# A change to a kernel

A Trainium2 kernel in Tile. Each change is traced through the code before it is run; then its result is given, and at the end why.

## The inputs

From the reference program:

~~~python
D_MODEL = 1024
BATCH = 1
SEQ = 256
DEPTH = 2
N_MIXERS = 2
HEAD_SIZE = 64
N_HEADS = D_MODEL // HEAD_SIZE
DECAY_LORA = 64
ICLR_LORA = 64
GATE_LORA = 160
GN_EPS = 64e-5
LRU_WIDTH = D_MODEL
LRU_BLOCK = 256
LRU_BLOCKS = LRU_WIDTH // LRU_BLOCK
CONV_WIDTH = 4
LRU_C = 8.0
D_FF = 7 * D_MODEL // 2
N_EXPERTS = 8
TOP_K = 2
NORM_EPS = 1e-6
N_RWKV = (DEPTH + 1) // 2
N_LRU = DEPTH // 2
N_DENSE = (DEPTH + 1) // 2
N_MOE = DEPTH // 2
kernel_name = 'hybrid_rwkv7_rglru_moe_adaln'
_drawn_inputs = setup_inputs
def setup_inputs(seed: int = 0) -> dict:
    key = jax.random.key(seed)
    counter = [0]
    def nxt():
        counter[0] += 1
        return jax.random.fold_in(key, counter[0])
    def nrm(shape, scale):
        return jax.random.normal(nxt(), shape, jnp.float32) * scale
    def unif(shape, lo, hi):
        return jax.random.uniform(nxt(), shape, jnp.float32, lo, hi)
    D, F, E, W = D_MODEL, D_FF, N_EXPERTS, LRU_WIDTH
    NR, NL, ND, NM = N_RWKV, N_LRU, N_DENSE, N_MOE
    u = unif((NL, W), 0.9, 0.999)
    a_base = u ** (1.0 / LRU_C)
    lam = jnp.log(a_base) - jnp.log1p(-a_base)
    return {
        'x': nrm((BATCH, SEQ, D), 1.0),
        'c': nrm((BATCH, D), 1.0),
        'ada_w': nrm((DEPTH, D, 6 * D), 0.1 * D ** -0.5),
        'ada_b': nrm((DEPTH, 6 * D), 0.01),
        'norm_g': 1.0 + nrm((DEPTH, 2, D), 0.05),
        'final_g': 1.0 + nrm((D,), 0.05),
        'rwkv_mu': unif((NR, 6, D), 0.0, 1.0),
        'rwkv_w_rkv': nrm((NR, 3, D, D), D ** -0.5),
        'rwkv_w_o': nrm((NR, D, D), D ** -0.5),
        'rwkv_w0': unif((NR, D), -6.0, -1.0),
        'rwkv_w1': nrm((NR, D, DECAY_LORA), 0.1 * D ** -0.5),
        'rwkv_w2': nrm((NR, DECAY_LORA, D), 0.1 * DECAY_LORA ** -0.5),
        'rwkv_a0': nrm((NR, D), 0.1),
        'rwkv_a1': nrm((NR, D, ICLR_LORA), D ** -0.5),
        'rwkv_a2': nrm((NR, ICLR_LORA, D), 0.1 * ICLR_LORA ** -0.5),
        'rwkv_g1': nrm((NR, D, GATE_LORA), D ** -0.5),
        'rwkv_g2': nrm((NR, GATE_LORA, D), GATE_LORA ** -0.5),
        'rwkv_k_k': 0.85 + nrm((NR, D), 0.05),
        'rwkv_k_a': 1.0 + nrm((NR, D), 0.05),
        'rwkv_r_k': nrm((NR, N_HEADS, HEAD_SIZE), 0.1),
        'rwkv_gn_w': 1.0 + nrm((NR, D), 0.05),
        'rwkv_gn_b': nrm((NR, D), 0.01),
        'lru_w_in': nrm((NL, D, 2 * W), D ** -0.5),
        'lru_conv_w': nrm((NL, CONV_WIDTH, W), CONV_WIDTH ** -0.5),
        'lru_conv_b': nrm((NL, W), 0.01),
        'lru_w_gates': nrm((NL, LRU_BLOCKS, LRU_BLOCK, 2 * LRU_BLOCK), LRU_BLOCK ** -0.5),
        'lru_b_gates': nrm((NL, LRU_BLOCKS, 2 * LRU_BLOCK), 0.01),
        'lru_lam': lam,
        'lru_w_out': nrm((NL, W, D), W ** -0.5),
        'ffn_w_gu': nrm((ND, D, 2 * F), D ** -0.5),
        'ffn_w_d': nrm((ND, F, D), F ** -0.5),
        'moe_w_router': nrm((NM, D, E), D ** -0.5),
        'moe_b_router': nrm((NM, E), 0.01),
        'moe_w_gu': nrm((NM, E, D, 2 * F), D ** -0.5),
        'moe_w_d': nrm((NM, E, F, D), F ** -0.5),
    }
def setup_inputs(seed=0):
    import zlib
    import numpy as np
    out = dict(_drawn_inputs(seed))
    spreads = {}
    factors = {'rwkv_w1': 8.0,
     'rwkv_w2': 8.0,
     'rwkv_gn_b': 2.911,
     'lru_b_gates': 24.279,
     'moe_b_router': 3.216}
    for name, (base, spread) in spreads.items():
        noise = np.random.default_rng([zlib.crc32(name.encode()), seed]).standard_normal(out[name].shape)
        drawn = base * np.exp(spread * noise) if base else spread * noise
        out[name] = __import__('jax').numpy.asarray(drawn.astype(out[name].dtype))
    for name, factor in factors.items():
        out[name] = (out[name] * factor).astype(out[name].dtype)
    return out
~~~

## The kernel

This version passes the check below. Parts that the changes do not touch are left out, as marked.

~~~python
import math
from contextlib import ExitStack
import concourse.bass as bass
import concourse.tile as tile
from concourse import mybir
F32 = mybir.dt.float32
F32R = mybir.dt.float32r
BF16 = mybir.dt.bfloat16
I32 = mybir.dt.int32
AF = mybir.ActivationFunctionType
ALU = mybir.AluOpType
AX = mybir.AxisListType
PSUM = bass.MemoryType.PSUM
P = 128
D = 1024
T = 256
KT = D // P
# ... lines 18 to 21 left out
E = 8
# ... lines 23 to 26 left out
_VECS = (
    [f"b{l}{q}" for l in range(2) for q in range(6)] + ["ng00", "ng01", "ng10", "ng11"]
    + [f"mu{i}" for i in range(6)] + ["w0", "a0", "k_k", "k_a", "r_k", "cw0", "cw1", "cw2", "cw3", "cb", "lam"]
)
VC = {n: 8 * i for i, n in enumerate(_VECS)}
# ... lines 32 to 37 stand in the diff
    CC[_n] = _o
    _o += _w
NCST = _o
def order(tc, ins, first):
    tc.add_manual_dep(ins.ins, first.ins.name, mybir.DependencyInfo(mybir.DependencyClass.NoSync, mybir.DependencyReason.DATA),
                      reason="issue order")
class InOrder:
    def __init__(self, tc, eng):
        self.tc, self.eng, self.on = tc, eng, False
# ... lines 47 to 52 left out
class Stream:
    def __init__(self, tc, ring, sp, rcols, pcols, ahead):
        self.tc, self.nc, self.ring, self.sp = tc, tc.nc, ring, sp
        self.rcols, self.pcols, self.ahead = rcols, pcols, ahead
        self.items = []
        self.emitted = self.used = self.tiles = self.rpos = self.spos = 0
        self.out = {}
        self.behind = self.split = None
    def add(self, ap, ncols, hook=None, whole=False, cut=False):
        o = 0
        while o < ncols:
            w = min(self.rcols, ncols - o)
            if hook is not None or whole:
                self.items.append(("hook" if hook else "whole", ap, o, w, hook))
            else:
                for q in range(0, w, self.pcols):
                    self.items.append(("cut" if cut else "piece", ap, o, w, q))
            o += w
    def raw(self):
        t = self.ring[self.rpos % len(self.ring)].tile([P, self.rcols], F32, tag="raw", name=f"rw{self.tiles}")
        self.tiles += 1
        self.rpos += 1
        return t
    def grow(self, pool, at=0):
# ... lines 77 to 82 left out
    def fill(self):
        seen = sum(1 for t in self.items[self.used:self.emitted] if t[0] != "hook")
        while self.emitted < len(self.items) and seen <= self.ahead:
            seen += self.items[self.emitted][0] != "hook"
            self._emit(self.emitted)
            self.emitted += 1
    def _emit(self, k):
        nc = self.nc
        kind, ap, o, w, x = self.items[k]
        if kind in ("hook", "whole"):
            rt = self.raw()
            nc.sync.dma_start(rt[:, :w], ap[:, o:o + w])
            self.out[k] = x(rt, o, w) if kind == "hook" else rt
            return
        n = min(self.pcols, w - x)
        if x == 0:
            self.cur = self.raw()
            if kind == "piece":
                nc.sync.dma_start(self.cur[:, :w], ap[:, o:o + w])
        src = self.cur[:, x:x + n]
        if kind == "cut":
            nc.sync.dma_start(src, ap[:, o + x:o + x + n])
        sp = self.sp[self.spos % len(self.sp)]
        wh, wl = (sp.tile([P, self.pcols], F32R, tag=t, name=f"{t}{k}") for t in ("wh", "wl"))
        self.spos += 1
        a = nc.scalar.copy(wh[:, :n], src)
        b = nc.vector.tensor_tensor(wl[:, :n], src, wh[:, :n].bitcast(F32), ALU.subtract)
# ... lines 110 to 112 left out
        self.split = (a, b)
        self.out[k] = (wh, wl)
    def next(self):
        while True:
            k = self.used
            self.used += 1
            seen = sum(1 for t in self.items[k + 1:self.emitted] if t[0] != "hook")
            while self.emitted < len(self.items) and (self.emitted <= k or seen < self.ahead):
                if self.emitted > k and self.items[self.emitted][0] != "hook":
                    seen += 1
                self._emit(self.emitted)
                self.emitted += 1
            r = self.out.pop(k)
# ... lines 126 to 143 stand in the diff
def overflow(tc, io, raw, mod, hh, hl, posm, msk, cmb, xt, gt2, iota, ident):
    nc = tc.nc
    V, S, TE = nc.vector, nc.scalar, nc.tensor
    with ExitStack() as ox:
        op = ox.enter_context(tc.tile_pool(name="ovf", bufs=1))
# ... lines 149 to 151 left out
        with tc.For_i(0, E, 1) as e:
# ... lines 153 to 157 left out
            for q, src in enumerate((posm, msk, cmb)):
                V.tensor_tensor(tmp, src, oh[:, None, :].broadcast_to([P, 2, E]), ALU.mult)
# ... lines 160 to 169 left out
            for k in range(KT):
                ps = pg.tile([P, P], F32, tag="t", name=f"ogp{k}")
                n = 0
                for src in (hh, hl):
                    for i in range(2):
                        TE.matmul(ps, src[:, i, k * P:(k + 1) * P].bitcast(F32), Pm[:, i, :], start=n == 0, stop=n == 3)
                        n += 1
                S.activation(xT[:, k, :], ps, AF.Identity, bias=mod(1, 3, k), scale=mod(1, 4, k))
            dn = [pg.tile([P, 512], F32, tag=f"dn{n}", name=f"odn{n}") for n in range(2)]
            for j in range(NJ):
                gu = []
                for z in range(2):
                    w = raw.tile([P, 4096], F32, tag="raw", name=f"ow{j}{z}")
# ... lines 183 to 186 left out
                    gu.append(ps)
# ... lines 188 to 194 left out
                S.copy(hT, ps)
                w = raw.tile([P, 4096], F32, tag="raw", name=f"owd{j}")
# ... lines 197 to 201 left out
            for n in range(2):
                y = op.tile([P, 512], F32, tag="oy", name=f"oy{n}")
                V.tensor_tensor(y, dn[n], gt2[:, n * 512:(n + 1) * 512], ALU.mult)
                for i in range(2):
                    ps = pg.tile([P, 512], F32, tag="t", name=f"osc{n}{i}")
                    TE.matmul(ps, PT[:, i, :], y, start=True, stop=True)
                    a_ = xt[:, i, n * 512:(n + 1) * 512]
                    V.scalar_tensor_tensor(a_, ps, col[:, 2, i:i + 1], a_, ALU.mult, ALU.add)
def kernel_body(tc, io, out, dbg=None):
# ... lines 211 to 213 left out
    V, S, TE = (InOrder(tc, g) for g in (nc.vector, nc.scalar, nc.tensor))
    def mm(o, l, r, start, stop):
        TE.matmul(o, l, r, start=start, stop=stop)
    def mm3(o, lh, ll, rh, rl, start, stop):
        mm(o, lh, rh, start, False)
        mm(o, lh, rl, False, False)
        mm(o, ll, rh, False, stop)
# ... lines 221 to 224 left out
    with ctx:
        cp = ctx.enter_context(tc.tile_pool(name="cp", bufs=1))
        vec = cp.tile([P, NV], F32, name="vec")
        x_src = io["x"].rearrange("(i p) d -> p i d", p=P)
        def vc(n, j):
            return vec[:, VC[n] + j:VC[n] + j + 1]
# ... lines 231 to 239 left out
        eps_n = cp.tile([P, 1], F32, name="eps_n")
# ... lines 241 to 252 left out
        def mod(l, seg, ct=None):
            m = l * 6 + seg
            return mods[:, m, :] if ct is None else mods[:, m, ct:ct + 1]
        def ada_cols(rt, l, seg, c0, n, behind=None):
            dst = mod(l, seg)
            for z in range(n):
                src = rt[:, z * D:(z + 1) * D]
                ins = V.scalar_tensor_tensor(src, src, 1.0, condr, ALU.mult, ALU.mult, accum_out=dst[:, c0 + z:c0 + z + 1])
                if behind is not None:
                    order(tc, ins, behind[1])
            cs = slice(c0, c0 + n)
            col = lambda nm: vec[:, VC[nm] + c0:VC[nm] + c0 + n]
            V.scalar_tensor_tensor(dst[:, cs], dst[:, cs], 0.0 if seg in (0, 3) else 1.0, col(f"b{l}{seg}"), ALU.add, ALU.add)
            if seg in (1, 4):
                V.tensor_tensor(dst[:, cs], dst[:, cs], col(f"ng{l}{seg // 4}"), ALU.mult)
        def ada(st, l, seg):
            st.add(io["ada"][l, seg], KT * D, lambda rt, o, w: ada_cols(rt, l, seg, o // D, w // D, st.behind))
        def rows(cols, dst, pool, psp, ptag, nm, dtag="diag", dbufs=1, pbufs=None):
            for half in range(2):
                dg = pool.tile([P, 512], F32, tag=dtag, name=f"dg{nm}{half}", bufs=dbufs)
                V.tensor_tensor(dg.rearrange("p (a b) -> p a b", a=4), ident[:, None, :].broadcast_to([P, 4, P]),
                                cols[:, half * 4:half * 4 + 4, None].broadcast_to([P, 4, P]), ALU.mult)
                ps = psp.tile([P, 512], F32, tag=ptag, name=f"rw{nm}{half}", bufs=pbufs)
                mm(ps, ones, dg, True, True)
                S.copy(dst[:, half * 512:(half + 1) * 512], ps)
        def rstd(pool, src, junk, nm):
            ss = pool.tile([P, 1], F32, tag="ssq", name="ssq" + nm)
            S.activation(junk, src, AF.Square, accum_out=ss)
            S.activation(ss, ss, AF.Sqrt, bias=eps_n, scale=1.0 / D)
            V.reciprocal(ss, ss)
            return ss
        def rstd_halves(ssh):
            rs = ssh[:, 0:1]
            V.tensor_tensor(rs, rs, ssh[:, 1:2], ALU.add)
            S.activation(rs, rs, AF.Sqrt, bias=eps_n, scale=1.0 / D)
            V.reciprocal(rs, rs)
            return rs
        def preload(func):
            return tc.keep_in_program_order(nc.scalar.activation(warm, eps_n, func))
        def add_half(pool, nm, i, n, ps, gtr, ssh, bufs=None):
            sl = slice(n * 512, (n + 1) * 512)
            tmp = pool.tile([P, 512], F32, tag="rtmp", name=f"rt{nm}{n}{i}", bufs=bufs)
            a = V.tensor_tensor(tmp, ps, gtr[:, sl], ALU.mult)
            V.tensor_tensor(xt[:, i, sl], xt[:, i, sl], tmp, ALU.add)
            return a, S.activation(tmp, xt[:, i, sl], AF.Square, accum_out=ssh[:, n:n + 1])
        def norm_t(pool, psp, ptag, nm, i, ssh):
            xn = pool.tile([P, D], F32, tag="xn", name=f"xn{nm}{i}")
            rs = rstd_halves(ssh)
            S.activation(xn[:, 0:512], xt[:, i, 0:512], AF.Copy, scale=rs)
            V.tensor_scalar(xn[:, 512:D], xt[:, i, 512:D], rs, None, ALU.mult)
            pss = []
            for c2 in range(2):
# ... lines 305 to 308 left out
                pss.append(ps)
            return pss
        def norm_m(pool, nm, i, pss, xh, xl, l, seg):
            tk = slice(i * P, (i + 1) * P)
            for c2, ps in enumerate(pss):
                h = [pool.tile([P, 2, P], F32, tag=f"hsp{z}", name=f"hsp{nm}{i}{c2}{z}", bufs=2) for z in range(2)]
                for z in range(2):
                    ct = c2 * 4 + 2 * z
                    V.tensor_scalar(h[0][:, z, :], ps[:, 2 * z, :], mod(l, seg + 1, ct), mod(l, seg, ct), ALU.mult, ALU.add)
                    S.activation(h[1][:, z, :], ps[:, 2 * z + 1, :], AF.Identity, bias=mod(l, seg, ct + 1),
                                 scale=mod(l, seg + 1, ct + 1))
                for z in range(2):
                    cs = slice(c2 * 4 + z, c2 * 4 + 4, 2)
                    a = S.copy(xh[:, cs, tk], h[z])
                    b = V.tensor_tensor(xl[:, cs, tk], h[z], xh[:, cs, tk].bitcast(F32), ALU.subtract)
            return a, b
        xpool = ctx.enter_context(tc.tile_pool(name="xp", bufs=1, side="right"))
        hp = ctx.enter_context(tc.tile_pool(name="xhl", bufs=1, side="right"))
        xt = xpool.tile([P, 2, D], F32, name="xt")
        wkr = ExitStack()
        raw = wkr.enter_context(tc.tile_pool(name="rawA", bufs=4, side="right"))
        psx = ExitStack()
        pa = psx.enter_context(tc.tile_pool(name="psA", bufs=2, space=PSUM))
# ... lines 332 to 334 left out
        psv = sv.enter_context(tc.tile_pool(name="slv", bufs=1, side="right"))
        r2 = ExitStack()
        p2 = r2.enter_context(tc.tile_pool(name="wk2", bufs=2, side="right"))
        rk = ExitStack()
        pk = rk.enter_context(tc.tile_pool(name="wkk", bufs=2, side="right"))
        r3 = ExitStack()
        p3 = r3.enter_context(tc.tile_pool(name="wk3", bufs=1, side="right"))
        r4 = ExitStack()
# ... lines 343 to 372 stand in the diff
        nc.sync.dma_start(xt, x_src)
        q.load(2)
        V.on = S.on = TE.on = True
        preload(AF.Silu)
        S.activation(condr, condr, AF.Silu)
# ... lines 378 to 380 left out
        Lw = p4.tile([P, KT, 288], F32, name="Lw")
# ... lines 382 to 384 left out
        wa2 = pk.tile([P, D], F32, name="wa2", bufs=1)
        Lm = p4.tile([P, KT, 288], F32, name="Lm")
        for j, o, w in ((3, 0, 64), (4, 64, 64), (5, 128, 160)):
            m = VC[f"mu{j}"]
            G.tensor_tensor(Lm[:, :, o:o + w], Lw[:, :, o:o + w], vec[:, m:m + 8, None].broadcast_to([P, KT, w]), ALU.mult)
# ... lines 390 to 404 stand in the diff
                ct = 2 * c2 + z
                for i in range(2):
                    TE.transpose(ps[:, z, i * P:(i + 1) * P], xn0[i][:, ct * P:(ct + 1) * P], ident)
            xnT.append(ps)
        kh = hp.tile([P, KT, T], F32R, tag="xh", name="kh")
        kl = hp.tile([P, KT, T], F32R, tag="xl", name="kl")
        rm = psv.tile([P, KT, T], F32, tag="s0", name="rm")
        def mixf(dst, j, ct):
            V.scalar_tensor_tensor(dst, xx[:, ct, :], vc(f"mu{j}", ct), hT[:, ct, 1:], ALU.mult, ALU.add)
        def mixsplit(j, nm, xh, xl, ct):
            tmp = pk.tile([P, T], F32, tag="mtmp", name=f"mt{nm}{ct}")
            mixf(tmp, j, ct)
            S.copy(xh[:, ct, :], tmp)
            V.tensor_tensor(xl[:, ct, :], tmp, xh[:, ct, :].bitcast(F32), ALU.subtract)
        lp = [pa.tile([P, 288], F32, tag="big", name=f"lp{i}") for i in range(2)]
# ... lines 420 to 424 left out
        def low_rank(z):
            for ct in (2 * z, 2 * z + 1):
                for i in range(2):
                    mm(lp[i], hT[:, ct, 1 + i * P:1 + (i + 1) * P], Lw[:, ct, :], ct == 0, False)
                for i in range(2):
                    mm(lp[i], xx[:, ct, i * P:(i + 1) * P], Lm[:, ct, :], False, ct == KT - 1)
        for z in range(4):
            if z > 0:
                ada_step(1, z)
                shifted(z - 1)
                low_rank(z - 1)
            ada_step(0, z)
            for ct in (2 * z, 2 * z + 1):
                S.activation(hT[:, ct, 1:], xnT[z][:, ct % 2, :], AF.Identity, bias=mod(0, 0, ct), scale=mod(0, 1, ct))
# ... lines 439 to 443 left out
        z1 = p4.tile([P, 8], F32, name="z1")
        z2 = p4.tile([P, 8], F32, name="z2")
        z3 = p4.tile([P, 8], F32, name="z3")
        lam = vec[:, VC["lam"]:VC["lam"] + 8]
        S.activation(z1, lam, AF.Abs)
        S.activation(z1, z1, AF.Exp, scale=-1.0)
# ... lines 450 to 454 left out
        V.reciprocal(z2, z2)
# ... lines 456 to 460 left out
        V.tensor_scalar(s2, s2, 2.0, None, ALU.mult)
        bgh = vec[:, VC["bg"]:VC["bg"] + 16]
        V.tensor_scalar(bgh, bgh, 0.5, None, ALU.mult)
        dump("hT", hT)
        psr = {}
# ... lines 466 to 472 stand in the diff
        r_mm(0)
        low_rank(3)
        hs = [p4.tile([P, 288], F32, name=f"hs{i}") for i in range(2)]
        sg1 = pl.tile([P, T], F32, name="sg1")
        sg2 = pl.tile([32, T], F32, name="sg2")
        psw = pa.tile([P, T], F32, tag="tp", name="psw", bufs=1)
        psg = pa.tile([P, 2, T], F32, tag="ss", name="psg", bufs=1)
        for i in range(2):
            tk = slice(i * P, (i + 1) * P)
            S.copy(hs[i], lp[i])
# ... lines 483 to 486 left out
        S.copy(hid[64:128, 1, :], psw[64:128, :])
        S.activation(sg1, psg[:, 0, :], AF.Tanh, scale=0.5)
        S.activation(sg2, psg[0:32, 1, :], AF.Tanh, scale=0.5)
# ... lines 490 to 500 left out
        pma = pm_x.enter_context(tc.tile_pool(name="wka", bufs=1))
        AR = pma.tile([P, KT, 2, 4, 64], F32, name="AR")
        def pair(ct, c, p0=0, p1=P):
            x = 2 * (c % 2)
            return AR[p0:p1, ct, c // 2, x:x + 2, :].rearrange("p x t -> p (x t)")
        G.memset(AR.rearrange("p k i x t -> p (k i) x t")[:, :, 1:3, 0], 1.0)
        kk0 = psv.tile([P, KT, T], F32, tag="s1", name="kk0")
        kp = p2.tile([P, KT, T], F32, name="kp", bufs=1)
        rT = p2.tile([P, KT, T], F32, name="rT", bufs=1)
        BKa = p2.tile([P, KT, 2, 4, 64], F32, name="BKa", bufs=1)
        scl = pma.tile([P, KT, 4], F32, name="scl")
        c4 = lambda ap: ap.rearrange("p (c t) -> p c t", c=4)
        ij = lambda ap: ap.rearrange("p (i j t) -> p i j t", i=2, j=2)
        def two(tl, c2, x):
# ... lines 515 to 525 stand in the diff
            mm(pwa.rearrange("p a t -> p (a t)"), wa2[:, ct * P:(ct + 1) * P], hid.rearrange("p a t -> p (a t)"), True, True)
            sg = pk.tile([P, T], F32, tag="sg", name=f"sg{ct}")
# ... lines 528 to 533 stand in the diff
            dec[ct] = th, cs
        def decays(ct):
            th, cs = dec.pop(ct)
            Ei = pk.tile([P, T], F32, tag="Ei", name=f"Ei{ct}")
            S.activation(Ei, cs, AF.Exp, scale=KAPPA)
            S.activation(kp[:, ct, :], th, AF.Identity, scale=hw0[:, 2, ct:ct + 1], bias=hw0[:, 3, ct:ct + 1])
            S.activation(AR[:, ct, :, outer, :], ij(cs), AF.Exp, scale=-KAPPA)
            S.activation(AR[:, ct, :, inner, 1:64], ij(cs)[:, :, :, 0:63], AF.Exp, scale=-KAPPA)
            S.activation(scl[:, ct, :], c4(cs)[:, :, 63], AF.Exp, scale=-KAPPA)
            V.scalar_tensor_tensor(BKa[:, ct, :, inner, :].rearrange("p i x t -> p i (x t)"),
                                   th.rearrange("p (i a) -> p i a", i=2), 1.0, Ei.rearrange("p (i a) -> p i a", i=2), ALU.add, ALU.mult)
            V.tensor_tensor(BKa[:, ct, :, outer, :], ij(kp[:, ct, :]), ij(Ei), ALU.mult)
        mt = {}
        def mix_k(ct):
            mt[ct] = pk.tile([P, T], F32, tag="mtmp", name=f"mtk{ct}")
            mixf(mt[ct], 1, ct)
            S.copy(kh[:, ct, :], mt[ct])
        def mix_k2(ct):
            V.tensor_tensor(kl[:, ct, :], mt[ct], kh[:, ct, :].bitcast(F32), ALU.subtract)
            mixf(vm[:, ct, :], 2, ct)
# ... lines 554 to 580 stand in the diff
            c2, z = divmod(ct, 2)
            if z == 0:
                psk[c2] = pa.tile([P, 2, T], F32, tag="kr", name=f"psk{c2}")
            ps = psk[c2][:, z, :]
            wh, wl = wk_.pop(ct)
            for k in range(KT):
                mm3(ps, wh[:, k * P:(k + 1) * P], wl[:, k * P:(k + 1) * P], kh[:, k, :], kl[:, k, :], k == 0, k == KT - 1)
        def k_out(ct):
            ps = psk[ct // 2][:, ct % 2, :]
            S.activation(kk0[:, ct, :], ps, AF.Copy, scale=vc("k_k", ct))
            sqs[ct] = pk.tile([P, T], F32, tag="sq", name=f"sq{ct}")
            S.activation(sqs[ct], kk0[:, ct, :], AF.Square)
        def k_norm(ct):
            mm(ss, ind[:, ct, :], sqs[ct], ct == 0, ct == KT - 1)
        def k_outs(c2):
            ps = psk[c2]
# ... lines 597 to 613 stand in the diff
            G.memset(UV(c)[64:128] if c % 2 == 0 else UV(c)[0:64], 0.0)
        pv, vts = {}, {}
        def v_mm(n, k):
            if k == 0:
# ... lines 618 to 624 stand in the diff
                for i in range(2):
                    v8 = pv[i].rearrange("p (h v) -> p h v", h=8)
# ... lines 627 to 640 stand in the diff
        BKt = pm.tile([P, KT, 4, 128], F32, name="BKt")
        MT = pm.tile([P, H, 4, 128], F32, name="MT")
        bons = p2.tile([32, T], F32, name="bons", bufs=1)
        bonT = pm.tile([P, 2, H], F32, name="bonT")
        bon = pa.tile([32, T], F32, tag="ss", name="bon", bufs=1)
        KO, RO = (64, 0), (0, 64)
        def bkc(ct, c, p0=0, p1=P):
            return BKa[p0:p1, ct, c // 2, 2 * (c % 2):2 * (c % 2) + 2, :].rearrange("p j t -> p (j t)")
        rnbs = {}
        def rnb_mm(c2, tag, bufs=None):
            rnbs[c2] = pa.tile([P, 2, T], F32, tag=tag, name=f"rnb{c2}", bufs=bufs)
            for z in range(2):
                mm(rnbs[c2][:, z, :], indT[:, 2 * c2 + z, :], rn, True, True)
        def kk_out(c2):
            kkn = p2.tile([P, 2, T], F32, tag="kkn", name=f"kkn{c2}")
            V.tensor_tensor(kkn, kk0[:, 2 * c2:2 * c2 + 2, :], rnbs[c2], ALU.mult)
            d = two(AR, c2, inner).rearrange("p a x t -> p a (x t)")
            kv = f2(kkn).rearrange("p a x t -> p a (x t)")
            V.tensor_tensor(d, kv, d, ALU.mult)
# ... lines 660 to 671 stand in the diff
                S.activation(bkc(ct, c), bkc(ct, c), AF.Copy, scale=scl[:, ct, c:c + 1])
            pst = pa.tile([P, 4, P], F32, tag="tp", name=f"pst{ct}", bufs=1)
            for c in range(4):
                TE.transpose(pst[:, c, :], bkc(ct, c), ident)
            S.copy(BKt[:, ct, :, :], pst)
# ... lines 677 to 680 left out
        for ct in range(KT):
# ... lines 682 to 686 left out
        s0 = psv.tile([P, 2, 32, 32], F32, tag="s0", name="s0")
        s1 = psv.tile([P, 2, 32, 32], F32, tag="s1", name="s1")
        Tw, T1, Xd = s1[:, 0], s0[:, 0], s0[:, 1]
        tm = s1[:, 1].rearrange("p a b -> p (a b)")
        for q4 in range(4):
            par, blk, r0 = 1 - q4 // 2, q4 % 2, 32 * q4
            src = MT[r0:r0 + 32, :, par::2, KO[par] + blk * 32:KO[par] + blk * 32 + 32].rearrange("p h c t -> p t h c")
            V.transpose(Tw[r0:r0 + 32, :, :], src)
        V.memset(Tw.rearrange("p a b -> p (a b)")[:, 0:1024:33], 1.0)
        for s in range(1, 31):
            n = 31 - s
            tv = tm[:, 0:n * s].rearrange("p (a b) -> p a b", a=n)
            V.tensor_tensor(tv, Tw[:, s + 1:32, s:s + 1].broadcast_to([P, n, s]),
                            Tw[:, s:s + 1, 0:s].broadcast_to([P, n, s]), ALU.mult)
            V.tensor_tensor(Tw[:, s + 1:32, 0:s], Tw[:, s + 1:32, 0:s], tv, ALU.add)
        for ct in range(KT):
            keys(ct)
            mm(bon, ind[:, ct, :], kp[:, ct, :], ct == 0, ct == KT - 1)
            v_mm((ct + 4) // 8, (ct + 4) % 8)
        S.copy(bons, bon)
        for i in range(2):
            ps = pa.tile([P, 32], F32, tag="tp", name=f"psb{i}", bufs=1)
            TE.transpose(ps, bons[:, i * P:(i + 1) * P], ident[0:32, 0:32])
            S.copy(bonT[:, i, :], ps[:, 0:H])
        for k in range(4, KT):
            v_mm(1, k)
        r2.close()
# ... lines 714 to 717 left out
        gv = px_.tile([P, 2, D], F32, name="gv")
        G.memset(Xf, 0.0)
        u0v = px_.tile([P, 2, H, 64], F32, name="u0v")
        for c in range(4):
            i, par = c // 2, c % 2
            ur = slice(64, 128) if par == 0 else slice(0, 64)
            for g in range(2):
                ps = pa.tile([P, 8, 64], F32, tag="y", name=f"u{c}{g}")
                for m in range(8):
                    h = g * 8 + m
                    mm(ps[ur, m, :], MT[:, h, c, KO[par]:KO[par] + 64], UV(c)[:, h, :], True, True)
                S.copy(u0v[ur, i, g * 8:g * 8 + 8, :], ps[ur])
        Q = px_.tile([P, 32, 32], F32, name="Q")
        for nh in range(2):
            for par in range(2):
                u0 = 64 * (1 - par)
                pq = pa.tile([P, 16, 32], F32, tag=("big", "kr")[par], name=f"pq{par}{nh}")
                for m in range(16):
                    n = nh * 16 + m
                    mm(pq[u0 + 32:u0 + 64, m, :], MT[u0:u0 + 32, n // 2, 2 * (n % 2) + par, KO[par] + 32:KO[par] + 64],
                       T1[u0:u0 + 32, n, :], True, True)
                V.tensor_copy(Q[u0 + 32:u0 + 64, nh * 16:(nh + 1) * 16, :], pq[u0 + 32:u0 + 64])
        for nh in range(2):
            for q4 in (2, 3, 0, 1):
                r0, blk, nn = 32 * q4, q4 % 2, slice(nh * 16, nh * 16 + 16)
                S.copy(Xf[r0:r0 + 32, nn, blk * 32:blk * 32 + 32], Xd[r0:r0 + 32, nn, :])
            for par in range(2):
                u0 = 64 * (1 - par)
                px = pa.tile([P, 16, 32], F32, tag=("big", "kr")[par], name=f"px{par}{nh}")
                for m in range(16):
                    n = nh * 16 + m
                    mm(px[u0:u0 + 32, m, :], Q[u0 + 32:u0 + 64, n, :], Xd[u0 + 32:u0 + 64, n, :], True, True)
# ... lines 750 to 752 left out
        V.on = S.on = TE.on = False
        yx = ExitStack()
        py_ = yx.enter_context(tc.tile_pool(name="yT", bufs=1, side="right"))
        yT = [py_.tile([P, KT, P], F32, name=f"yT{i}") for i in range(2)]
        ch = ExitStack()
        pc = ch.enter_context(tc.tile_pool(name="chp", bufs=2, side="right"))
        Sb = [[pc.tile([P, 4, 2, 64], F32, name=f"Sb{g}{z}", bufs=1) for z in range(2)] for g in range(2)]
        for g in range(2):
# ... lines 761 to 768 stand in the diff
                mm(ps, sg1[:, i * P:(i + 1) * P], G2[:, n * 512:(n + 1) * 512], True, False)
                mm(ps, sg2[:, i * P:(i + 1) * P], G2[0:32, 1024 + n * 512:1024 + (n + 1) * 512], False, True)
                S.copy(gv[:, i, n * 512:(n + 1) * 512], ps)
            for pp in range(2):
                pr = slice(64 * pp, 64 * pp + 64)
                G.tensor_tensor(bg[pr, i, :].rearrange("p (h v) -> p h v", h=H), UV(2 * i + pp)[pr],
                                bonT[pr, i, :, None].broadcast_to([64, H, 64]), ALU.mult)
            G.tensor_tensor(bg[:, i, :], bg[:, i, :], gn[:, D:2 * D], ALU.add)
            G.tensor_tensor(bg[:, i, :], bg[:, i, :], gv[:, i, :], ALU.mult)
            G.tensor_tensor(gv[:, i, :], gv[:, i, :], gn[:, 0:D], ALU.mult)
        Sc = [None, None]
        ys = {}
        def y_mm(c):
            par = c % 2
            tr = slice(64 * par, 64 * par + 64)
            for g in range(2):
                ps = pa.tile([P, 8, 64], F32, tag="y", name=f"y{c}{g}")
                for m in range(8):
                    h = g * 8 + m
                    mm(ps[tr, m, :], MT[:, h, c, RO[par]:RO[par] + 64], UV(c)[:, h, :], True, True)
                d = ys[c // 2, g][tr]
                if c == 0:
                    S.copy(d, ps[tr])
# ... lines 792 to 794 left out
        def gnorm(i):
            b8 = lambda a: a[:, :, None].broadcast_to([P, 8, 64])
            for g in range(2):
# ... lines 798 to 804 left out
                S.activation(y2, yc, AF.Square)
                V.tensor_reduce(va, y2, AX.X, ALU.add)
                S.activation(va, va, AF.Sqrt, bias=eps_g, scale=1.0 / 64)
                V.reciprocal(va, va)
# ... lines 809 to 814 left out
        def ytr(i):
            for g in range(2):
                pt = pa.tile([P, 4, P], F32, tag="big", name=f"ypt{i}{g}")
                for z in range(4):
                    TE.transpose(pt[:, z, :], yn[i, g][:, z * P:(z + 1) * P], ident)
                S.copy(yT[i][:, g * 4:g * 4 + 4, :], pt)
        for c in range(4):
# ... lines 822 to 824 left out
            for g in range(2):
                if par == 0:
                    ys[i, g] = pc.tile([P, 8, 64], F32, tag=f"ys{g}", name=f"ys{c}{g}")
                if c > 0:
                    sp = pa.tile([P, 8, 64], F32, tag="kr", name=f"as{c}{g}")
                    for m2 in range(4):
                        mm(sp[:, 2 * m2:2 * m2 + 2, :], pair(g * 4 + m2, c), Sc[g][:, m2, :, :], True, True)
                u0 = u0v[ur, i, g * 8:g * 8 + 8, :]
                if c > 0:
                    V.tensor_tensor(u0, u0, sp[ur], ALU.add)
                    S.copy(ys[i, g][tr], sp[tr])
                pu0.append(u0)
            if c > 0:
                y_mm(c - 1)
            if 0 < c < 3:
                for g in range(2):
                    for m in range(2):
                        pr = slice(64 * m, 64 * m + 64)
                        sb = scl[pr, g * 4:g * 4 + 4, c:c + 1].broadcast_to([64, 4, 64])
                        V.tensor_tensor(Sb[g][c % 2][pr, :, m, :], Sc[g][pr, :, m, :], sb, ALU.mult)
            for g in range(2):
                ps = pa.tile([P, 8, 64], F32, tag="big", name=f"v{c}{g}")
                for m in range(8):
                    mm(ps[ur, m, :], Xf[ur, 2 * (g * 8 + m) + i, :], pu0[g][:, m, :], True, True)
                h8 = slice(g * 8, g * 8 + 8)
                if g == 0:
                    S.copy(UV(c)[ur, h8, :], ps[ur])
                else:
                    V.tensor_copy(UV(c)[ur, h8, :], ps[ur])
            for g in range(2):
                if c == 3:
                    continue
                sps = pa.tile([P, 4, 64], F32, tag=("ss", "tp")[g], name=f"s{c}{g}", bufs=1)
                for m in range(8):
                    ct, p0 = g * 4 + m // 2, 64 * (m % 2)
                    mm(sps[p0:p0 + 64, m // 2, :], BKt[:, ct, c, p0:p0 + 64], UV(c)[:, g * 8 + m, :], True, True)
                Sn = Sb[g][c % 2]
                for m in range(2):
                    pr = slice(64 * m, 64 * m + 64)
                    if c == 0:
                        (S.copy if m == 0 else V.tensor_copy)(Sn[pr, :, m, :], sps[pr])
                    else:
                        V.tensor_tensor(Sn[pr, :, m, :], sps[pr], Sn[pr, :, m, :], ALU.add)
                Sc[g] = Sn
            if c < 2:
# ... lines 870 to 882 stand in the diff
        wk.close()
# ... lines 884 to 889 stand in the diff
        xl = hp.tile([P, KT, T], F32R, tag="xl", name="fxl")
        op_ = yx.enter_context(tc.tile_pool(name="wop", bufs=2, side="right"))
        gtr = op_.tile([P, D], F32, name="gtr", bufs=1)
        rows(mod(0, 2), gtr, op_, pa, "kr", "g1")
        pss = []
        preload(AF.Sqrt)
        for i in range(2):
            for n in range(2):
                po = pa.tile([P, 512], F32, tag="y", name=f"po{n}{i}")
                for k in range(KT):
                    mm(po, yT[i][:, k, :], wo[2 * n + k // 4][:, (k % 4) * 512:(k % 4 + 1) * 512], k == 0, k == KT - 1)
                add_half(op_, "w", i, n, po, gtr, ssq[:, 1, i, :], 1)
            pss.append(norm_t(op_, (pa, pa), (("big", "big"), ("kr", "kr"))[i], "n1", i, ssq[:, 1, i, :]))
# ... lines 903 to 907 left out
        dump("x1", xt)
# ... lines 909 to 915 left out
        nc.sync.dma_start(br, io["b_router"].broadcast_to([P, E]))
# ... lines 917 to 920 left out
        pf = fx.enter_context(tc.tile_pool(name="ffn", bufs=1))
        pb = fx.enter_context(tc.tile_pool(name="ffn2", bufs=2))
        pg = fx.enter_context(tc.tile_pool(name="psG", bufs=3, space=PSUM))
        pd = fx.enter_context(tc.tile_pool(name="psD", bufs=1, space=PSUM))
        gtr = pf.tile([P, D], F32, name="gtr2")
# ... lines 926 to 931 left out
        def ffn_gu(fb):
            ps = pg.tile([P, 2, T], F32, tag="g", name=f"fgu{fb}")
            for kh in range(2):
                wh, wl = st.next()
                for z in range(2):
                    for k4 in range(4):
                        k = kh * 4 + k4
                        o = k4 * 256 + z * P
                        mm3(ps[:, z, :], wh[:, o:o + P], wl[:, o:o + P], xh[:, k, :], xl[:, k, :],
# ... lines 941 to 943 left out
        for j in range(8):
# ... lines 945 to 948 left out
            if j > 0:
                ada(st, *segs[j - 1])
                st.add(io["ffn_d"][j - 1], 4096)
        hq = {}
        def ffn_act(fb, ps):
# ... lines 954 to 959 left out
            S.copy(hh, hm)
            V.tensor_tensor(hl, hm, hh.bitcast(F32), ALU.subtract)
            hq[fb] = (hh, hl)
        for j in range(8):
# ... lines 964 to 967 left out
            if 0 < j < 7:
                for q in range(4):
                    fb = 4 * (j - 1) + q
                    hh, hl = hq.pop(fb)
                    ffn_down(fb, hh, hl, st.next())
            if j == 4:
                rows(mod(0, 5), gtr, pb, pg, "g", "g2")
        V.tensor_tensor(wrs, wr, mod(1, 4)[:, :, None].broadcast_to([P, KT, E]), ALU.mult)
        V.tensor_tensor(wr, wr, mod(1, 3)[:, :, None].broadcast_to([P, KT, E]), ALU.mult)
        table = preload(AF.Sqrt)
# ... lines 978 to 984 left out
        st.ahead = 3
# ... lines 986 to 1004 left out
        st.ahead = 4
# ... lines 1006 to 1012 left out
        rp = rx.enter_context(tc.tile_pool(name="rt", bufs=1, side="right"))
        lx = ExitStack()
        pf = lx.enter_context(tc.tile_pool(name="lru", bufs=1))
        pb = lx.enter_context(tc.tile_pool(name="lru2", bufs=2))
        lpx = ExitStack()
        pg = lpx.enter_context(tc.tile_pool(name="psL", bufs=4, space=PSUM))
        po_ = lpx.enter_context(tc.tile_pool(name="psLo", bufs=1, space=PSUM))
# ... lines 1020 to 1031 left out
        def lin(nm, c2):
            ps = pg.tile([P, 2, T], F32, tag="g", name=f"lin{nm}{c2}")
            for q in range(2):
                wh, wl = st.next()
# ... lines 1036 to 1039 left out
        for c2 in range(4):
# ... lines 1041 to 1047 left out
        rt = st.next()
# ... lines 1049 to 1075 left out
        st.behind = None
# ... lines 1077 to 1082 left out
        for c2 in range(4):
            ps = lin("g", c2)
            cs = slice(2 * c2, 2 * c2 + 2)
            g2 = pb.tile([P, 512], F32, tag="g2", name=f"g2{c2}").rearrange("p (a t) -> p a t", a=2)
# ... lines 1087 to 1091 left out
            for q in range(2):
                ct = 2 * c2 + q
                hs.append(pb.tile([P, T], F32, tag="hs", name=f"hs{ct}"))
                V.tensor_tensor_scan(hs[q], rr[:, ct, :], tt[c2][:, q, :], 0.0, ALU.mult, ALU.add)
                V.scalar_tensor_tensor(hs[q], hs[q], 0.25, xc[:, ct, :], ALU.mult, ALU.mult)
            oh.append(pf.tile([P, 2, T], F32R, tag=f"tt{c2}", name=f"oh{c2}"))
            ol.append(pf.tile([P, 2, T], F32R, tag=f"ii{c2}", name=f"ol{c2}"))
# ... lines 1099 to 1141 left out
        for i in range(2):
# ... lines 1143 to 1145 left out
            lps.append(po_.tile([P, 512], F32, tag=f"o{i}0", name=f"lgp{i}")[:, 0:E])
# ... lines 1147 to 1151 left out
        st.ahead = 3
# ... lines 1153 to 1228 left out
        for k2 in range(4):
# ... lines 1230 to 1258 left out
        o1 = rp.tile([P, 2, E], F32, name="o1")
        o2 = rp.tile([P, 2, E], F32, name="o2")
# ... lines 1261 to 1276 left out
        def gu_half(e, ps):
            xs = xg[e // 2]
            for q in range(4):
                wh, wl = st.next()
# ... lines 1281 to 1319 left out
        def down(s, hT2, qs=range(4)):
# ... lines 1321 to 1324 left out
            for q in qs:
                wh, wl = st.next()
# ... lines 1327 to 1360 left out
        o = rawC.tile([P, 4096], F32, tag="raw", name="fo")[:, 0:2 * D].rearrange("p (i d) -> p i d", i=2)
# ... lines 1362 to 1390 left out
def pack(inputs):
    import numpy as np
    f = lambda n: np.asarray(inputs[n])
    io = {}
# ... lines 1395 to 1414 left out
    for ct in range(8):
# ... lines 1416 to 1430 left out
    g2 = f("rwkv_g2")[0]
# ... lines 1432 to 1465 left out
    io = {n: nc.dram_tensor(n, a.shape, mybir.dt.from_np(a.dtype), kind="ExternalInput").ap() for n, a in arrays.items()}
# ... lines 1467 to 1471 left out
~~~

## The check

Each version is built for the chip and then run in the instruction-level simulator with its race detector on. The run must end, and the outputs must be finite and agree with the reference within bounds. A version can fail by a data race, a semaphore race, a deadlock, NaN or inf, wrong values, a read of memory that it has not written, or a refusal by the build. The simulator fills memory that was never written with NaN and refuses most reads of bytes that still belong to an earlier tile. Tile gives a tile its slot at its first write; tiles of one tag take their slots in the order in which the code first writes them, while other ready work may be reordered; a deadlock over slots is found when the kernel is built.

## Change 1, to the kernel above

~~~diff
--- before.py
+++ after.py
@@ -32,6 +32,7 @@
 VC["bg"] = 8 * len(_VECS)
 VC["ident"] = VC["bg"] + 16
 NV = VC["ident"] + 128
+ORDER = ("10 00 11 01 12 02 13 03 r0 r1 20 r2 21 r3 22 k0 23 k1 k2 k3 v0 30 v1 v2 v3 31 32 33 g2 gn o0 o1 o2 o3")
 CC = {}
 _o = 0
 for _n, _w in (("mask", 256), ("tri", 128), ("iota", 128), ("ind", 256), ("smask", 256), ("lt8", 64)):
@@ -126,18 +127,17 @@
             if r is not None:
                 return r
 class RawQueue:
-    def __init__(self, nc, pool, bufs):
-        self.nc, self.pool, self.bufs = nc, pool, bufs
-        self.items, self.tiles, self.used = [], [], 0
-    def add(self, ap):
-        self.items.append(ap)
+    def __init__(self, nc, pool, bufs, items):
+        self.nc, self.pool, self.bufs, self.items = nc, pool, bufs, items
+        self.tiles, self.used = [], 0
     def load(self, n):
         while len(self.tiles) < min(len(self.items), n):
-            ap = self.items[len(self.tiles)]
+            ap = self.items[len(self.tiles)][1]
             t = self.pool.tile([P, 2048], F32, tag="raw", name=f"rq{len(self.tiles)}")
             self.nc.sync.dma_start(t[:, :ap.shape[1]], ap)
             self.tiles.append(t)
-    def next(self):
+    def next(self, name):
+        assert self.items[self.used][0] == name, (name, self.items[self.used][0])
         self.load(self.used + self.bufs)
         self.used += 1
         return self.tiles[self.used - 1]
@@ -343,30 +343,19 @@
         p4 = r4.enter_context(tc.tile_pool(name="wk4", bufs=1, side="right"))
         wk = ExitStack()
         pl = wk.enter_context(tc.tile_pool(name="wkl", bufs=1))
-        q = RawQueue(nc, raw, 4)
-        for z in range(4):
-            q.add(io["ada"][0, 1, :, z * 2048:(z + 1) * 2048])
-            q.add(io["ada"][0, 0, :, z * 2048:(z + 1) * 2048])
-        for z in range(4):
-            q.add(io["w_r"][:, z * 2048:(z + 1) * 2048])
-        for z in range(4):
-            q.add(io["w_k"][:, z * 2048:(z + 1) * 2048])
-            if z > 1:
-                q.add(io["ada"][0, 2, :, (z - 2) * 2048:(z - 1) * 2048])
-        for z in range(2, 4):
-            q.add(io["ada"][0, 2, :, z * 2048:(z + 1) * 2048])
-        for z in range(4):
-            q.add(io["w_v"][:, z * 2048:(z + 1) * 2048])
-        q.add(io["lora_g2"])
-        q.add(io["gn"].rearrange("r d -> (r d)")[None, :].broadcast_to([P, 2 * D]))
-        for seg in (3, 4):
-            for z in range(4):
-                q.add(io["ada"][0, seg, :, z * 2048:(z + 1) * 2048])
-        for z in range(4):
-            q.add(io["w_o"][:, z * 2048:(z + 1) * 2048])
+        src = {"g2": io["lora_g2"], "gn": io["gn"].rearrange("r d -> (r d)")[None, :].broadcast_to([P, 2 * D])}
+        for n in "rkvo":
+            src.update({f"{n}{z}": io[f"w_{n}"][:, z * 2048:(z + 1) * 2048] for z in range(4)})
+        for seg in range(5):
+            src.update({f"{seg}{z}": io["ada"][0, seg, :, z * 2048:(z + 1) * 2048] for z in range(4)})
+        q = RawQueue(nc, raw, 4, [(n, src[n]) for n in ORDER.split()])
+        ada_t = {}
+        def ada_half(seg, ct):
+            if ct % 2 == 0:
+                ada_t[seg] = q.next(f"{seg}{ct // 2}")
+            ada_cols(ada_t[seg][:, (ct % 2) * D:(ct % 2 + 1) * D], 0, seg, ct, 1)
         def ada_step(seg, z):
-            rt = q.next()
-            ada_cols(rt, 0, seg, 2 * z, 2)
+            ada_cols(q.next(f"{seg}{z}"), 0, seg, 2 * z, 2)
         nc.sync.dma_start(vec, io["vec"])
         nc.sync.dma_start(condr, io["c"].broadcast_to([P, D]))
         q.load(1)
@@ -390,15 +379,17 @@
         hid = pk.tile([P, 2, T], F32, name="hid", bufs=1)
         G.memset(hid, 0.0)
         xnT = []
-        xn0 = [p4.tile([P, D], F32, name=f"xn0{i}") for i in range(2)]
-        ss0 = [p4.tile([P, 1], F32, name=f"ss0{i}") for i in range(2)]
-        for i in range(2):
-            S.activation(xn0[i], xt[:, i, :], AF.Square, accum_out=ss0[i])
+        xn2 = psv.tile([P, 2, D], F32, tag="s1", name="xn2")
+        xn0 = [xn2[:, i, :] for i in range(2)]
+        preload(AF.Sqrt)
         ada_step(1, 0)
-        for i in range(2):
-            S.activation(ss0[i], ss0[i], AF.Sqrt, bias=eps_n, scale=1.0 / D)
-            V.reciprocal(ss0[i], ss0[i])
-            S.activation(xn0[i], xt[:, i, :], AF.Copy, scale=ss0[i])
+        ss0 = p4.tile([P, 2], F32, name="ss0")
+        S.activation(xn0[0], xt[:, 0, :], AF.Square, accum_out=ss0[:, 0:1])
+        V.scalar_tensor_tensor(xn0[1], xt[:, 1, :], 1.0, xt[:, 1, :], ALU.mult, ALU.mult, accum_out=ss0[:, 1:2])
+        S.activation(ss0, ss0, AF.Sqrt, bias=eps_n, scale=1.0 / D)
+        V.reciprocal(ss0, ss0)
+        S.activation(xn0[0], xt[:, 0, :], AF.Copy, scale=ss0[:, 0:1])
+        V.tensor_scalar(xn0[1], xt[:, 1, :], ss0[:, 1:2], None, ALU.mult)
         for c2 in range(4):
             ps = pa.tile([P, 2, T], F32, tag=("kr", "y")[c2 % 2], name=f"ntp0{c2}")
             for z in range(2):
@@ -466,7 +457,7 @@
         def r_mm(ct):
             c2, z = divmod(ct, 2)
             if z == 0:
-                psr[c2] = pa.tile([P, 2, T], F32, tag="kr", name=f"psr{c2}"), q.next()
+                psr[c2] = pa.tile([P, 2, T], F32, tag="kr", name=f"psr{c2}"), q.next(f"r{c2}")
             ps, rt = psr[c2]
             for k in range(KT):
                 mm(ps[:, z, :], rt[:, z * D + k * P:z * D + (k + 1) * P], rm[:, k, :], k == 0, k == KT - 1)
@@ -515,11 +506,10 @@
             return tl[:, 2 * c2:2 * c2 + 2, :, x, :].rearrange("p a i x t -> p (a i) x t")
         f2 = lambda ap: ap.rearrange("p a (i x t) -> p (a i) x t", i=2, x=2)
         outer, inner = slice(0, 4, 3), slice(1, 3)
-        def r_out(c2):
-            ps = psr[c2][0]
-            V.tensor_tensor(two(AR, c2, outer), f2(ps), two(AR, c2, outer), ALU.mult)
-            for z in range(2):
-                S.activation(rT[:, 2 * c2 + z, :], ps[:, z, :], AF.Copy, scale=vc("r_k", 2 * c2 + z))
+        def r_out(ct):
+            S.copy(rT[:, ct, :], psr[ct // 2][0][:, ct % 2, :])
+        def r_dec(c2):
+            V.tensor_tensor(two(AR, c2, outer), f2(rT[:, 2 * c2:2 * c2 + 2, :]), two(AR, c2, outer), ALU.mult)
         dec = {}
         def rates(ct):
             pwa = pa.tile([P, 2, T], F32, tag="y", name=f"pwa{ct}")
@@ -528,6 +518,9 @@
             S.activation(sg, pwa[:, 0, :], AF.Tanh, bias=hw0[:, 0, ct:ct + 1], scale=0.5)
             th = pk.tile([P, T], F32, tag="th", name=f"th{ct}")
             S.activation(th, pwa[:, 1, :], AF.Tanh, bias=hw0[:, 1, ct:ct + 1], scale=0.5)
+            dec[ct] = th, sg
+        def logs(ct):
+            th, sg = dec[ct]
             V.tensor_scalar(sg, sg, 0.5, 0.5, ALU.mult, ALU.add)
             cs = pk.tile([P, T], F32, tag="cs", name=f"cs{ct}")
             V.tensor_tensor_scan(cs, smask, sg, 0.0, ALU.mult, ALU.add)
@@ -554,27 +547,43 @@
         wk_, kts = {}, {}
         def split_k(ct):
             if ct % 2 == 0:
-                kts[ct // 2] = q.next()
-            wh = pk.tile([P, D], F32R, tag="wh", name=f"wkh{ct}")
-            wl = pk.tile([P, D], F32R, tag="wl", name=f"wkl{ct}")
+                kts[ct // 2] = q.next(f"k{ct // 2}")
+            wh = pk.tile([P, D], F32R, tag="wh", name=f"wkh{ct}", bufs=3)
+            wl = pk.tile([P, D], F32R, tag="wl", name=f"wkl{ct}", bufs=3)
             src = kts[ct // 2][:, (ct % 2) * D:(ct % 2 + 1) * D]
             S.copy(wh, src)
             V.tensor_tensor(wl, src, wh.bitcast(F32), ALU.subtract)
             wk_[ct] = wh, wl
+        r_out(0)
+        rates(0)
         mix_k(0)
+        mix_k(1)
+        r_out(1)
+        mix_k2(0)
+        logs(0)
         for ct in range(KT):
-            rates(ct)
-            mix_k2(ct)
             if ct < KT - 1:
-                mix_k(ct + 1)
+                rates(ct + 1)
             if ct < KT - 2:
                 r_mm(ct + 2)
+                mix_k2(ct + 1)
+            if ct == KT - 2:
+                mix_k2(KT - 1)
             decays(ct)
+            if ct < KT - 1:
+                logs(ct + 1)
+            if ct < KT - 2:
+                r_out(ct + 2)
+                mix_k(ct + 2)
             if ct % 2 == 1:
-                r_out(ct // 2)
+                r_dec(ct // 2)
+            ada_half(2, ct)
+            if ct == 4:
+                split_k(0)
+            if ct == 6:
+                split_k(1)
         preload(AF.Sqrt)
-        split_k(0)
-        split_k(1)
+        split_k(2)
         ss = pa.tile([32, T], F32, tag="ss", name="ss", bufs=1)
         psk, sqs = {}, {}
         def k_mm(ct):
@@ -597,17 +606,17 @@
             kc = kp[:, 2 * c2:2 * c2 + 2, :]
             V.tensor_tensor(kc, ps, kc, ALU.mult)
             V.tensor_tensor(two(BKa, c2, outer), f2(ps), two(BKa, c2, outer), ALU.mult)
-            V.tensor_tensor(kc, rT[:, 2 * c2:2 * c2 + 2, :], kc, ALU.mult)
+            for ct in (2 * c2, 2 * c2 + 1):
+                V.scalar_tensor_tensor(kp[:, ct, :], rT[:, ct, :], vc("r_k", ct), kp[:, ct, :], ALU.mult, ALU.mult)
         for ct in range(KT):
             k_mm(ct)
             if ct > 0:
                 k_norm(ct - 1)
-            if 0 < ct < KT - 1:
-                split_k(ct + 1)
             k_out(ct)
-            if ct in (3, 5, 7):
+            if ct + 3 < KT:
+                split_k(ct + 3)
+            if ct % 2 == 0 and ct > 0:
                 k_outs(ct // 2 - 1)
-                ada_step(2, ct // 2 - 1)
         UVt = [hp.tile([P, 2, H, 64], F32, tag=t, name=f"UV{t}") for t in ("xh", "xl")]
         UV = lambda c: UVt[c // 2][:, c % 2]
         for c in range(4):
@@ -618,7 +627,7 @@
                 for i in range(2):
                     pv[i] = pa.tile([P, 512], F32, tag="kr", name=f"psv{i}{n}")
             if k % 4 == 0:
-                vts[0] = q.next()
+                vts[0] = q.next(f"v{2 * n + k // 4}")
             for i in range(2):
                 mm(pv[i], vm[:, k, i * P:(i + 1) * P], vts[0][:, (k % 4) * 512:(k % 4 + 1) * 512], k == 0, k == KT - 1)
             if k == KT - 1:
@@ -627,14 +636,16 @@
                     S.copy(UV(2 * i)[0:64, n * 8:(n + 1) * 8, :], v8[0:64])
                     S.copy(UV(2 * i + 1)[64:128, n * 8:(n + 1) * 8, :], v8[64:128])
         rn = p2.tile([32, T], F32, name="rn", bufs=1)
-        k_norm(KT - 1)
+        for k in range(4):
+            v_mm(0, k)
+            if k == 0:
+                k_norm(KT - 1)
         V.tensor_scalar(rn, ss, 1e-24, None, ALU.max)
         S.activation(rn, rn, AF.Sqrt)
         V.reciprocal(rn, rn)
         k_outs(3)
-        ada_step(2, 3)
-        for k in range(4):
-            v_mm(0, k)
+        ada_half(3, 0)
+        ada_half(3, 1)
         r3.close()
         rk.close()
         pm = pm_x.enter_context(tc.tile_pool(name="wkm", bufs=1))
@@ -660,12 +671,13 @@
             d = two(BKa, c2, inner).rearrange("p a x t -> p a (x t)")
             V.scalar_tensor_tensor(d, d, -0.5, kv, ALU.mult, ALU.mult)
         def prod(ct):
+            ps = [pa.tile([P, 4, P], F32, tag="big", name=f"psa{ct}{h}") for h in range(2)]
+            for c in range(4):
+                for h in range(2):
+                    mm(ps[h][:, c, :], bkc(ct, c, 64 * h, 64 * h + 64), pair(ct, c, 64 * h, 64 * h + 64), True, True)
             for h in range(2):
-                ps = pa.tile([P, 4, P], F32, tag="big", name=f"psa{ct}{h}")
-                for c in range(4):
-                    mm(ps[:, c, :], bkc(ct, c, 64 * h, 64 * h + 64), pair(ct, c, 64 * h, 64 * h + 64), True, True)
                 V.tensor_tensor(MT[:, 2 * ct + h, :, :].rearrange("p (i j) t -> p i j t", i=2),
-                                ps.rearrange("p (i j) t -> p i j t", i=2),
+                                ps[h].rearrange("p (i j) t -> p i j t", i=2),
                                 mask[:, None, :, :].broadcast_to([P, 2, 2, P]), ALU.mult)
         def keys(ct):
             for c in range(4):
@@ -761,8 +773,10 @@
             for z in range(2):
                 G.memset(Sb[g][z], 0.0)
         bg = pc.tile([P, 2, D], F32, name="bg", bufs=1)
-        G2 = q.next()
-        gn = q.next()
+        for z in range(1, 4):
+            ada_step(3, z)
+        G2 = q.next("g2")
+        gn = q.next("gn")
         def gate(i):
             for n in range(2):
                 ps = pa.tile([P, 512], F32, tag="y", name=f"psgv{i}{n}")
@@ -870,13 +884,10 @@
                 gate(c)
             if c == 2:
                 gnorm(0)
-        for seg in (3, 4):
-            for z in range(4):
-                ada_step(seg, z)
         y_mm(3)
         ytr(0)
         gnorm(1)
-        wo = [q.next() for _ in range(4)]
+        wo = [q.next(f"o{z}") for z in range(4)]
         ytr(1)
         ch.close()
         pm_x.close()
@@ -884,6 +895,7 @@
         rawB = ctx.enter_context(tc.tile_pool(name="rawB", bufs=5))
         spB = ctx.enter_context(tc.tile_pool(name="spB", bufs=4))
         st = Stream(tc, [rawB] * 5, [spB] * 4, 4096, 1024, 3)
+        ada(st, 0, 4)
         st.add(io["ffn_gu"][0], 4096)
         st.fill()
         xh = hp.tile([P, KT, T], F32R, tag="xh", name="fxh")
~~~

### Trace

1. Hunks in diff order.
- `ORDER`: 34 names for the raw queue.
- `RawQueue`: takes (name, ap) pairs; `next(name)` asserts the name.
- Queue set-up: `src` dictionary, new `ada_half`; segment 4 leaves the queue.
- First norm: `xn0` moves from `p4` to `psv` tag "s1"; one `ss0` [P,2]; half of the work moves to VectorE; Sqrt is preloaded.
- `r_mm` names its tile. `r_out` becomes per `ct`; `r_dec` takes over the AR product; `logs` is split from `rates`.
- Mixing loop is re-pipelined; "wh"/"wl" go to 3 buffers; `ada_half(2, ct)` and early `split_k`.
- `k_outs`: `r_k` is applied through `scalar_tensor_tensor`. The k loop has new split and `k_outs` positions.
- `v_mm` names its tile. The four `v_mm(0, k)` move ahead of `rn` and `k_outs(3)`, with `k_norm(KT - 1)` inside; `ada_half(3, 0/1)` added.
- `prod`: both "big" tiles are filled alternately.
- Tail: `ada_step(3, 1..3)` moves before "g2"; `wo` is named; `ada(st, 0, 4)` enters the stream.

2. Does the order of `next` calls match `ORDER`? The norm and its loop consume 10 00 11 01 12 02 13 03, then `r_mm(0)` takes r0. Loop ct=0: `r_mm(2)` takes r1, `ada_half(2,0)` takes 20. ct=2: r2, 21. ct=4: r3, 22, then `split_k(0)` takes k0. ct=6: 23; `split_k(1)` is odd and takes nothing. After the loop `split_k(2)` takes k1; in the k loop ct=1 takes k2 and ct=3 takes k3. Then v0, 30, v1 (`v_mm(0,4)`), v2, v3, 31 32 33, g2, gn, o0..o3. All 34 agree, and every name has a `src` entry, so the assert stays silent.

3. Can the four-slot raw ring wedge? `next` for item u loads item u+3 into the slot of u-1. `next("20")` (item 10) starts item 13 over item 9 (r1), which `r_mm(3)` reads later, at ct=1. That read needs only item 9 and earlier work; items 10 to 12 precede 13 on the sync queue. Item 18 over 14 (22), read by `ada_half(2,5)`, and item 19 over 15 (k0), read by `split_k(1)`, have the same shape. Each waiting DMA depends on a read that does not need that DMA.

4. First norm: who writes `ss0` before Sqrt? Column 0 comes from `S.activation(... accum_out=ss0[:, 0:1])`, column 1 from `V.scalar_tensor_tensor(... accum_out=ss0[:, 1:2])`. `xn2` is 2*1024*4 = 8192 bytes, the size of `kk0` [P,8,256] in the same tag. Its last printed readers are the `TE.transpose` calls, well before the `kk0` write in `k_out`. The VectorE operands are SBUF tensors on all 128 partitions, so both inputs start in the same quadrant.

5. Mixing loop buffers. "mtmp" has 2: `mix_k(0)`, `mix_k(1)`, `mix_k2(0)`; at ct=0 `mix_k2(1)` comes before `mix_k(2)`, and at ct=5 `mix_k2(6)` before `mix_k(7)`; ct=6 does `mix_k2(7)`. "sg"/"th": `rates(2)` at ct=1 follows `logs(0)` and `decays(0)`. PSUM "kr": `psr[2]` at ct=2 reuses `psr[0]`, already drained by `r_out(0)` and `r_out(1)`. `r_dec(3)` at ct=7 uses `rT` from `r_out(7)` at ct=5 and AR from `decays(7)`. These orders hold.

6. Algebra of the bonus: `rT` now holds plain r, and `k_outs` computes (rT * r_k) * kp, where earlier `rT` held r*r_k. The same product results.

7. k loop and "kr" slots (`pa` has `bufs=2`). `psk[0]`, `psk[1]` fill the two slots; `psk[2]` at ct=4 takes the slot freed by `k_outs(0)` at ct=2; `psk[3]` at ct=6 takes that freed by `k_outs(1)` at ct=4. At ct=6 `k_outs(2)` frees `psk[2]`. `psk[3]` is still held: `if ct % 2 == 0 and ct > 0` reaches only c2 = 0, 1, 2, so `k_outs(3)` is left to the code after the loop. "wh" with 3: `split_k(3)` comes after `k_mm(0)`; no trouble.

8. What does the moved `v_mm(0, 0)` need? `pv[i] = pa.tile([P, 512], F32, tag="kr", ...)` for i = 0 and 1, and both are first written at k=0. `pv[0]` takes `psk[2]`'s slot. `pv[1]` needs `psk[3]`'s, and its release requires the reads in `k_outs(3)`: `V.tensor_tensor(kc, ps, kc, ALU.mult)` and the BKa product, both on VectorE.

9. Can `k_outs(3)` run before the `pv[1]` matmul? On VectorE the printed order is `V.tensor_scalar(rn, ss, 1e-24, None, ALU.max)`, `V.reciprocal(rn, rn)`, then `k_outs(3)`. The first reads `ss`, whose accumulation ends only with `k_norm(KT - 1)`, `mm(ss, ..., ct == KT - 1)`. That matmul is now issued under `if k == 0:` after `v_mm(0, 0)`, so it stands behind the `pv[1]` matmul on TensorE.

10. The cycle: the matmul to `pv[1]` waits for the `psk[3]` slot; that waits for `k_outs(3)`; that stands behind `tensor_scalar(rn, ss)`; that waits for `k_norm(7)`; that stands behind the matmul to `pv[1]`. The removed order had `k_norm(KT - 1)`, `rn` and `k_outs(3)` all before the first `v_mm`, so `psk[3]` was free by then.

11. Could the scheduler lift `k_norm(7)` or `k_outs(3)` forward? `V.on = S.on = TE.on = True` is in force here and turns off only after the `px` section; `V` and `TE` are `InOrder` wrappers, and `mm` goes through `TE`. The wrapper's body is left out, but its name and `tc.keep_in_program_order` in `preload` point to program order per engine. The Trainium skill also states that matmuls start and complete in program order and that VectorE's queue is strict FIFO, so nothing after the build could break the cycle. Could another "kr" slot serve? There are two, and no `bufs` override is given.

12. Remaining places. `prod` writes its row halves into two separate PSUM tiles, hence two banks. `ada(st, 0, 4)` adds two hook items of 4096 columns; `ada_cols` returns None, so `next` skips them and `st.behind` is None. With `ahead` 3, `fill` still emits the four ffn pieces, and three raw tiles fit in five. "31" to "33" are consumed before "g2", as ordered. The 8 KiB added for "wh"/"wl" faces 8 KiB less in `p4`; the full sum cannot be formed from the printed lines.

13. Weighing: queue names, ring reuse, the norm and the bonus algebra close. The "kr" slot cycle at the moved `v_mm(0, 0)` does not depend on timing once both engines keep program order, and slots are assigned while the kernel is built. The forecast is a deadlock reported by the build, with the one reservation that the `InOrder` body is unseen.

Verdict before the run: it deadlocks (chance of passing: 7 in 100).

### Result

The version deadlocked.

~~~text
DeadlockException: Deadlock detected!
Tile rq24_921 (needed by I-922, InstDMACopy from kernel.py::137) is waiting for a slot of tag 'raw' of pool 'rawA' (bufs=4); all of that tag's slots are held by rq20_624, rq21_691, rq22_762, rq23_903.
Tile psv10_902 (needed by I-906, InstMatmult from kernel.py::51) is waiting for a slot of tag 'kr' of pool 'psA' (bufs=2); all of that tag's slots are held by psk3_833, psv00_901.
If the tiles on a line above must be live at the same time, raise bufs= for their tag or give some of them another tag.
  line 1480, in kernel: with _tile.TileContext(nc) as tc:
~~~

## Trying a fix

Steps 8 to 10 found this. `psv10_902` is `pv[1]`; the held `kr` slots are `psk3_833`, which only `k_outs(3)` can still free, and `psv00_901`, the new `pv[0]`. `rq24_921` merely follows: it is `v3`, waiting for `v0` in `rq20_624`, which the stuck `v_mm` calls read.

~~~diff
--- before.py
+++ after.py
@@ -637,4 +637,5 @@
                     S.copy(UV(2 * i + 1)[64:128, n * 8:(n + 1) * 8, :], v8[64:128])
         rn = p2.tile([32, T], F32, name="rn", bufs=1)
+        k_outs(3)
         for k in range(4):
             v_mm(0, k)
@@ -644,5 +645,4 @@
         S.activation(rn, rn, AF.Sqrt)
         V.reciprocal(rn, rn)
-        k_outs(3)
         ada_half(3, 0)
         ada_half(3, 1)
~~~

`k_outs(3)` reads `psk[3]`, `rT`, `kp` and `BKa`, not `rn`. Ahead of the `rn` work it frees the slot without `k_norm(KT - 1)`, so `pv[1]` can proceed and the early `v_mm` calls stay. No space is added. The remaining risk is a hidden second fault: `prod` now holds both `big` slots at once, and the lines that call `rnb_mm` and `prod` are left out. A pass is likely. Chance of passing: 84 in 100.

The patched version passed the check.

The run confirms that the version builds and passes the check once `k_outs(3)` leads; it was not run on a chip. The patch cures the fault and keeps the early `v_mm` calls with `k_norm(KT - 1)` behind the first. It gives up having the `rn` work ahead of `k_outs(3)` on VectorE. By the code, moving `k_norm(KT - 1)` ahead of the loop instead would also cut the cycle (not run).

## Why change 1 failed

When all slots of its tag are held, a tile's first write waits until an earlier tile of that tag has had its last use, and under program order per engine that last use must not stand behind anything that needs the waiting write. Tile's slot assignment at the first write gives the rule. Before the change, the drain of the last k tile and everything ahead of it on VectorE preceded the first `v_mm`, so both slots could come free.

On a chip. The build stops while the instructions are being ordered, so no program exists and nothing reaches a chip.

The trace in hindsight. Steps 7 to 10 decided it, by following the two "kr" slots and then the wait through `tensor_scalar`; they hold. Step 11 rested on the left-out body of `InOrder`; I-906's origin, kernel.py::51, falls in those left-out lines, and the result bears out its program order. Step 3 closed the raw ring as a source of its own; the `rawA` line does not contradict that, since `rq20` is held for the stalled `v_mm`. Step 12's space sum was left open there; the patched version, which makes the same tiles, passed the check.

To carry over. When a change moves a tile's first write ahead of the last use of an earlier tile of the same tag, count that tag's slots at the new position. If none is free, follow what that last use waits for, through data and through program order on each engine, to see whether any of it stands behind the waiting write.
